# A change to a kernel

A Trainium2 kernel in raw Bass. Each change is traced through the code before it is run; then its result is given, and at the end why.

## The inputs

From the reference program:

~~~python
D_MODEL = 1024
BATCH = 1
SEQ = 512
DEPTH = 1
D_MIX = D_MODEL
POOL_WIDTH = D_MIX // 4
POOL_WINDOWS = (2, 4, 8, 16)
POOL_GROUP = POOL_WIDTH // len(POOL_WINDOWS)
ATT_WIDTH = D_MIX - POOL_WIDTH
HEAD_DIM = 64
N_ATT_HEADS = ATT_WIDTH // HEAD_DIM
DILATED_GROUPS = ((128, 1), (512, 4), (2048, 16))
ATT_BLOCK = 128
N_BUCKETS = 32
MAX_DISTANCE = 2048
N_EXPERTS = 32
TOP_K = 4
D_FF = D_MODEL
SWIGLU_LIMIT = 7.0
SWIGLU_ALPHA = 1.702
MOE_BLOCK = 128
RMS_EPS = 1e-5
NEG_INF = -1e30
kernel_name = 'hybrid_pool_dilated_attn_moe'
_drawn_inputs = setup_inputs
def setup_inputs(seed: int = 0) -> dict:
    key = jax.random.key(seed)
    ks = jax.random.split(key, 16)
    f32 = jnp.float32
    n_in = POOL_WIDTH + 3 * ATT_WIDTH
    nrm = lambda k, shape, scale: jax.random.normal(k, shape, f32) * scale
    return {
        'x': jax.random.normal(ks[0], (BATCH, SEQ, D_MODEL), f32),
        'norm1_g': 1.0 + nrm(ks[1], (DEPTH, D_MODEL), 0.05),
        'w_in': nrm(ks[2], (DEPTH, D_MODEL, n_in), D_MODEL ** -0.5),
        'pool_w': nrm(ks[3], (DEPTH, len(POOL_WINDOWS), POOL_GROUP, POOL_GROUP), POOL_GROUP ** -0.5),
        'pool_scale': 1.0 + nrm(ks[4], (DEPTH, POOL_WIDTH), 0.1),
        'rel_bias': nrm(ks[5], (N_BUCKETS, N_ATT_HEADS), 0.5),
        'w_out': nrm(ks[6], (DEPTH, D_MIX, D_MODEL), D_MIX ** -0.5),
        'norm2_g': 1.0 + nrm(ks[7], (DEPTH, D_MODEL), 0.05),
        'router_w': nrm(ks[8], (DEPTH, D_MODEL, N_EXPERTS), D_MODEL ** -0.5),
        'router_b': nrm(ks[9], (DEPTH, N_EXPERTS), 0.01),
        'w_gate_up': nrm(ks[10], (DEPTH, N_EXPERTS, D_MODEL, 2 * D_FF), D_MODEL ** -0.5),
        'b_gate_up': nrm(ks[11], (DEPTH, N_EXPERTS, 2 * D_FF), 0.02),
        'w_down': nrm(ks[12], (DEPTH, N_EXPERTS, D_FF, D_MODEL), D_FF ** -0.5),
        'b_down': nrm(ks[13], (DEPTH, N_EXPERTS, D_MODEL), 0.02),
        'final_g': 1.0 + nrm(ks[14], (D_MODEL,), 0.05),
    }
def setup_inputs(seed=0):
    import zlib
    import numpy as np
    out = dict(_drawn_inputs(seed))
    spreads = {}
    factors = {'b_gate_up': 5.538, 'b_down': 6.299}
    for name, (base, spread) in spreads.items():
        noise = np.random.default_rng([zlib.crc32(name.encode()), seed]).standard_normal(out[name].shape)
        drawn = base * np.exp(spread * noise) if base else spread * noise
        out[name] = __import__('jax').numpy.asarray(drawn.astype(out[name].dtype))
    for name, factor in factors.items():
        out[name] = (out[name] * factor).astype(out[name].dtype)
    return out
~~~

## The kernel

This version passes the check below. Parts that the changes do not touch are left out, as marked.

~~~python
import math
from contextlib import ExitStack
import concourse.bass as bass
import numpy as np
from concourse import mybir
F32 = mybir.dt.float32
F16 = mybir.dt.float16
I32 = mybir.dt.int32
U32 = mybir.dt.uint32
ALU = mybir.AluOpType
ACT = mybir.ActivationFunctionType
AX = mybir.AxisListType
P = 128
D = 1024
S = 512
TT = S // P
KT = D // P
# ... lines 18 to 27 left out
E = 32
# ... lines 29 to 34 left out
CH = 32
# ... lines 36 to 41 left out
UNIT = 2048
RING = 18
MIX_RING = 12
MIXR = KT * S + 64
# ... lines 46 to 58 left out
SOON = 2
# ... lines 60 to 64 left out
C_ID, C_TRI, C_ONE = 0, 128, 256
# ... lines 66 to 70 left out
C_PART = 467
# ... lines 72 to 82 left out
BSPLIT = 4
BPIECE = 5 * Q // BSPLIT
BSTEP = CH // BSPLIT
# ... lines 86 to 128 left out
def program(nc, x, w_in, w_out, norm1, norm2, final_g, rel_bias, pool_w, pool_scale, router_w,
# ... lines 130 to 135 left out
    with ExitStack() as ctx:
        def sb(name, shape, dt=F32):
            return ctx.enter_context(nc.sbuf_tensor(name, shape, dt))
        def sem(name):
            return ctx.enter_context(nc.semaphore(name))
        def psum(name, banks):
            return ctx.enter_context(nc.psum_tensor(name, [P, 512 * banks], F32))
        bank01, bank2, bank3, bank4, bank56, bank7 = (psum("bank01", 2), psum("bank2", 1), psum("bank3", 1),
                                                      psum("bank4", 1), psum("bank56", 2), psum("bank7", 1))
        bank = [bank01[:, 0:512], bank01[:, 512:1024], bank2, bank3, bank4, bank56[:, 0:512], bank56[:, 512:1024], bank7]
# ... lines 146 to 149 left out
        hT = sb("hT", [P, KT, S])
        mixr = arena[:, MIX_RING * UNIT:MIX_RING * UNIT + MIXR]
        mixT = mixr[:, 0:KT * S].rearrange("p (k s) -> p k s", k=KT)
        gain = sb("gain", [P, D])
        cst = sb("cst", [P, C_END])
        rw = sb("rw", [P, KT, E + 1])
        bias_row = sb("bias_row", [P, BPIECE])
        rb = sb("rb", [P, E])
        relb = sb("relb", [BUCKETS + 1, HEADS])
        pw = sb("pw", [P, 2, PG])
        pscale = sb("pscale", [P, 2])
        work = arena[:, MIX_RING * UNIT + MIXR:]
        warm = hT[:, KT - 1, :]
        ident = cst[:, C_ID:C_ID + P]
        tri_c = cst[:, C_TRI:C_TRI + P]
        ones = cst[:, C_ONE:C_ONE + P]
        st = sb("st", [P, 96])
        ssq, rstd = st[:, 0:4], st[:, 4:8]
        neg_max, row_sum, row_inv = st[:, 8:10], st[:, 10:12], st[:, 12:14]
        row_max = st[:, 14:16]
        eps = st[:, 16:17]
        gates, gsum, ginv = st[:, 20:36], st[:, 36:40], st[:, 40:44]
        lacking = st[:, 56:57]
        job_r, job_p, keep_s = st[:, 44:48], st[:, 48:48 + LISTS], st[:, 52:52 + LISTS]
        qk = work[:, 0:2048].rearrange("p (b w s) -> p b w s", b=2, w=2)
        v = work[:, 2048:5120].rearrange("p (t c) -> p t c", t=TT)
        prob = work[:, 5120:7680].rearrange("p (h n) -> p h n", h=2)
        probT = work[:, 7680:10240].rearrange("p (h n) -> p h n", h=2)
        btab = work[:, 10240:12288].rearrange("p (b h n) -> p b h n", b=2, h=2)
        hbuf = work[:, 5120:7168].rearrange("p (b d) -> p b d", b=2)
        sq_junk = work[:, 7680:8704]
        r_sb = work[0:HEADS, 8704:8704 + RLEN]
        sel_sb = work[0:BUCKETS + 1, 9344:9344 + RLEN]
# ... lines 183 to 188 stand in the diff
        topi = work[:, o + 160:o + 192].bitcast(U32).rearrange("p (t k) -> p t k", t=TT)
        topf = work[:, o + 192:o + 224].rearrange("p (t k) -> p t k", t=TT)
        sorting = work[:, o + 288:o + 288 + 2 * TT * TOPK]
        pairwise = work[:, o + 224:o + 224 + TT * TOPK * TOPK].rearrange("p (t j k) -> p t j k", t=TT, j=TOPK)
        chose = work[:, o + 224:o + 736].rearrange("p (t k e) -> p t k e", t=TT, k=TOPK)
        mask = work[:, o + 736:o + 800].bitcast(F16).rearrange("p (t e) -> p t e", t=TT)
        tri16 = work[:, 11568:11632].bitcast(F16)
        ones16 = work[:, 11632:11696].bitcast(F16)
        rank = work[:, o + 864:o + 992].rearrange("p (t e) -> p t e", t=TT)
        pos4 = work[:, o + 992:o + 1120].rearrange("p (t e) -> p t e", t=TT)
        cnt = work[:, o + 1120:o + 1152]
        nblk = work[:, o + 1152:o + 1184]
        tmp32 = work[:, o + 1184:o + 1216]
        blk_end = work[:, o + 1216:o + 1248]
        before = work[:, o + 1248:o + 1280]
        jcol = work[:, o + 1280:o + 1296]
        jdiag = work[:, 11696:11696 + ROWS * JOBS_MAX]
        over = work[:, o + 1296:o + 1296 + E * (BLOCKS - 1)].rearrange("p (e b) -> p e b", e=E)
        jobs_f = work[:, 9824:9824 + ROWS * JOBS_MAX].rearrange("p (r n) -> p r n", r=ROWS)
        jobs_i = sb("jobs_i", [P, ROWS, JOBS_MAX], I32)
        njobs_i = sb("njobs_i", [P, 8], I32)
        ahead = sb("ahead", [16, 2, 4])
        gu = work[:, 8128:9152].rearrange("p (b n) -> p b n", b=2)
        sg = work[:, 11568:12080].rearrange("p (b n) -> p b n", b=2)
        bt = gain[:, 0:4 * Q]
        bt_third = hT[:, 3, Q:2 * Q]
        act_q = [hT[:, 1, Q:2 * Q], work[:, 9152:9152 + Q]]
        yb_pair = hT[:, 6, :]
        yb_third = hT[:, 7, 0:Q]
        final_gain = ring[:, MIX_RING, 0:D]
# ... lines 219 to 229 left out
        hot = work[:, 10240:10240 + TT * LISTS * P // 2].bitcast(F16).rearrange("p (t n) -> p t n", t=TT)
        slot = work[:, 11264:11264 + LISTS * P // 2].bitcast(F16)
        pcol = work[:, 11520:11528].bitcast(F16)[:, 0:3 * TT].rearrange("p (t n) -> p t n", t=TT)
        idx_t = work[:, 11536:11536 + 2 * LISTS].rearrange("p (c n) -> p c n", c=LISTS)
        idx_g = work[:, 11552:11552 + NCH].bitcast(U32)
        idx_s = work[:, 11560:11560 + 2].bitcast(U32)
        xg = hT[:, 0:2, :].rearrange("p a (c n) -> p (a c) n", c=2)
        xT = hT[:, 2:4, :].rearrange("p a (c n) -> p (a c) n", c=2)
        aT_pair = hT[:, 4, :].rearrange("p (k c s) -> p k c s", k=KT, c=2)
        aT_third = hT[:, 5, 0:Q].rearrange("p (k s) -> p k s", k=KT)
# ... lines 240 to 245 left out
        ssq_done = sem("ssq_done")
        sqrt_done = sem("sqrt_done")
        router_scaled = sem("router_scaled")
        h_done = sem("h_done")
        tr_done = sem("tr_done")
        tr_act = sem("tr_act")
        tr_dve = sem("tr_dve")
        relb_one = sem("relb_one")
        r_mm, r_copied, r_out = sem("r_mm"), sem("r_copied"), sem("r_out")
        bt_in = [sem(f"bt_in{b}") for b in range(2)]
        proj_done = sem("proj_done")
        proj_act = sem("proj_act")
        u_pad = sem("u_pad")
        pooled = sem("pooled")
        poolmm = sem("poolmm")
        pool_out = sem("pool_out")
        score_done = sem("score_done")
        score_read = sem("score_read")
        negmax_done = sem("negmax_done")
        exp_done = sem("exp_done")
        inv_done = sem("inv_done")
        norm_done = sem("norm_done")
        pt_done = sem("pt_done")
        pt_dve, pt_act = sem("pt_dve"), sem("pt_act")
        pv_done = sem("pv_done")
        att_out = sem("att_out")
        op_done = sem("op_done")
        op_half, x2_half = sem("op_half"), sem("x2_half")
        h2_last, half_routed = sem("h2_last"), sem("half_routed")
        warm_set = sem("warm_set")
# ... lines 276 to 281 stand in the diff
        h2_out = [sem(f"h2_out{b}") for b in range(2)]
        lg_done, lg_copied = sem("lg_done"), sem("lg_copied")
        step = sem("step")
        mask_done = sem("mask_done")
        rank_mm, cnt_mm = sem("rank_mm"), sem("cnt_mm")
        jdiag_done, jobs_mm, jobs_done = sem("jdiag_done"), sem("jobs_mm"), sem("jobs_done")
        gate_in, gate_exp = sem("gate_in"), sem("gate_exp")
        xg_zero = sem("xg_zero")
        hot_done = sem("hot_done")
        idx_mm = sem("idx_mm")
        idx_done = sem("idx_done")
        gathered_first, gathered = [sem(f"gathered_first{c}") for c in range(NCH)], sem("gathered")
        x_done = sem("x_done")
        bias_zero, bias_in, bias_spread = sem("bias_zero"), sem("bias_in"), sem("bias_spread")
        gu_done = sem("gu_done")
        gu_read = sem("gu_read")
        gate_clamped, up_clamped = sem("gate_clamped"), sem("up_clamped")
        prod_done, sig_done = sem("prod_done"), sem("sig_done")
        actq_done, act_done = sem("actq_done"), sem("act_done")
        dn_done, third_done, y_done = sem("dn_done"), sem("third_done"), sem("y_done")
        scattered = sem("scattered")
        ranks_in = [sem(f"ranks_in{k}") for k in range(TOPK - 1)]
        last_in = [sem(f"last_in{t}") for t in range(TT)]
        sum_done, fin_done, out_done = sem("sum_done"), sem("fin_done"), sem("out_done")
        tail_scaled, tail_ready, tail_done = sem("tail_scaled"), sem("tail_ready"), sem("tail_done")
        pstep = sem("pstep")
# ... lines 308 to 313 stand in the diff
        @block.sync
        def _(sp):
            def groups_before(n):
                return V_GROUPS + 2 * max(n - V_UNITS, 0)
            def load_x(t):
                sp.dma_start(xs[:, t, :], xv[t]).then_inc(x_in[t], 16)
            load_x(0)
            sp.dma_start(cst[:, :], consts).then_inc(cst_in, 16)
            load_x(1)
            for n in range(PRE):
                if n >= MIX_RING:
                    sp.wait_ge(proj_done, groups_before(n - MIX_RING + 1))
                s = mix_slot(n)
                if n < IN_UNITS:
                    src = w_in[n]
                else:
                    a = (n - IN_UNITS) * 2 * P
                    src = w_out[a:a + 2 * P, :].rearrange("(k p) n -> p k n", p=P)
                dst = ring[:, s, :] if n < IN_UNITS else ring[:, s, :].rearrange("p (k n) -> p k n", k=2)
                sp.dma_start(dst, src).then_inc(mix_full[s], 16)
                if n < 2:
                    load_x(2 + n)
                if n == V_UNITS:
                    for dst, src in ((relb[0:BUCKETS, :], rel_bias), (sel_sb, selector), (rw[:, :, :], router_w),
                                     (rb[:, :], router_b[0].partition_broadcast(P)), (pw[:, :, :], pool_w),
                                     (pscale[:, :], pool_scale)):
                        sp.dma_start(dst, src).then_inc(small_in, 16)
            def ring_slot(half, u):
                return u + JOB_UNITS if half and u < HALF else u
            def wait_read(job, u, low=None):
                if u + 2 == KT:
                    sp.wait_ge(gu_done, low + AHEAD)
                elif u + 2 == JOB_UNITS:
# ... lines 347 to 413 left out
            last = more * 2 + 1
# ... lines 415 to 422 left out
            load_part(expert(last), last, 1, late, more * 2, counted(last))
# ... lines 424 to 443 left out
        def _(pe):
# ... lines 445 to 450 left out
            def transposes(src, groups, parts=range(2)):
                for g in parts:
                    if groups >= 2:
                        pe.wait_ge(tr_act if g == 0 else tr_dve, groups // 2)
                    for k in range(4):
                        mm = pe.transpose(bank[4 + g][:, k * P:(k + 1) * P],
                                          src[:, (4 * g + k) * P:(4 * g + k + 1) * P], ident)
# ... lines 458 to 468 left out
            def project_unit(unit):
                pe.wait_ge(mix_full[mix_slot(unit)], 16)
                for half in range(2):
                    w = ring[:, mix_slot(unit), :].rearrange("p (k n) -> p k n", k=KT)
                    b = projection_bank()
                    for k in range(KT):
                        mm = pe.matmul(b[:, :], w[:, k, half * P:(half + 1) * P], hT[:, k, :],
# ... lines 476 to 480 left out
            def project_values(t):
                pe.wait_ge(tr_act, t + 1)
                pe.wait_ge(tr_dve, t + 1)
                for g, units in enumerate((range(2), range(2, V_UNITS))):
                    b = projection_bank()
                    for n, unit in enumerate(units):
# ... lines 487 to 489 left out
                        for k in range(KT):
                            mm = pe.matmul(b[:, n * 256:(n + 1) * 256], hT[:, k, t * P:(t + 1) * P], w[:, k, :],
# ... lines 492 to 506 left out
            def flip(pr, i):
# ... lines 508 to 512 left out
                for h in range(2):
                    for kb in range(i + 1):
                        a = (tri(i) + kb) * P
                        mm = pe.transpose(bank[4 + h][:, kb * P:(kb + 1) * P], prob[:, h, a:a + P], ident)
# ... lines 517 to 531 left out
            def project_out(t, n, ks):
                b = bank[2 * (t % 2) + n][:, :]
                for k in ks:
                    s = mix_slot(IN_UNITS + k // 2)
                    if t == 0 and n == 0 and k % 2 == 0:
                        pe.wait_ge(mix_full[s], 16 * ((IN_UNITS + k // 2) // MIX_RING + 1))
                    c = (k % 2) * D + n * 512
                    mm = pe.matmul(b, mixT[:, k, t * P:(t + 1) * P], ring[:, s, c:c + 512],
                                   start=(k == 0), stop=(k == KT - 1))
                    if n == 1 and k == KT - 1:
                        mm.then_inc(op_done, 1)
                    elif t == TT - 1 and n == 0 and k == KT - 1:
                        mm.then_inc(op_half, 1)
                    elif t == TT - 1 and n == 1 and k % 2 == 1:
                        mm.then_inc(out_used, 1)
            def first_tile_parts():
# ... lines 548 to 550 left out
                for u in range(2 * (KT - 2)):
# ... lines 552 to 554 left out
                    project_out(0, n, range(k, k + 1))
                    if u % 3 == 2:
                        yield
            def second_tile_parts():
                pe.wait_ge(score_read, TT * PAIRS)
                for k in range(KT - 2):
                    for n in range(2):
                        project_out(1, n, range(k, k + 1))
# ... lines 563 to 565 left out
                for tile in range(2):
                    for n in range(2):
                        project_out(tile, n, range(KT - 2, KT - 1))
# ... lines 569 to 584 left out
                    ahead = project_unit(5 + it)
                else:
                    ahead = second_tile_parts() if it == PAIRS else first_tile_parts()
                for i in range(TT):
                    if it < PAIRS:
                        next(ahead)
                    if it >= 1:
                        flip(it - 1, i)
                    if it == PAIRS:
                        next(ahead)
                    if it < PAIRS:
                        if i == 0:
                            pe.wait_ge(proj_act, V_GROUPS + 2 + 2 + 2 * it)
                        scores(it, i)
                    if it >= 1:
                        values(it - 1, i)
                for _ in ahead:
                    pass
                if it in (1, 2):
                    m = it - 1
                    if m == 0:
                        pe.wait_ge(pooled, 4)
                    else:
                        pe.wait_ge(pool_out, 1)
                    for g in range(2):
                        r = slice(g * PG, (g + 1) * PG)
                        mm = pe.matmul(bank[7][r, :], pw[r, m, :], pa[r, m, 8:8 + S], start=True, stop=True)
                    mm.then_inc(poolmm, 1)
            def keep_warm(n, cols=512):
                for _ in range(n):
                    pe.matmul(bank[5][:, 0:cols], ident, cst[:, 0:cols], start=True, stop=True)
# ... lines 616 to 636 stand in the diff
            pe.wait_ge(pt_act, TT * PAIRS)
            for n in range(2):
                project_out(0, n, range(KT - 1, KT))
            for n in range(2):
                project_out(1, n, range(KT - 1, KT))
            pe.wait_ge(x2_done, 1)
            project_out(2, 0, range(KT))
            flip_h2(0)
# ... lines 645 to 650 stand in the diff
                    for u in range(t + 1):
                        mm = pe.matmul(b[:, t * E:(t + 1) * E], tri16 if u == t else ones16, mask[:, u, :],
                                       start=(u == 0), stop=(u == t))
                return mm
            def counts(tiles, b):
# ... lines 656 to 689 stand in the diff
                    for t in range(TT):
                        mm = pe.matmul(bank[7][:, 4 * c:4 * c + 3], hot[:, t, c * P:(c + 1) * P], pcol[:, t, :],
                                       start=(t == 0), stop=(t == TT - 1))
                mm.then_inc(idx_mm, 1)
            def job_table():
                pe.wait_ge(jdiag_done, 1)
                pe.matmul(bank[6][:, 0:ROWS * JOBS_MAX], ones, jdiag, start=True, stop=True).then_inc(jobs_mm, 1)
            def soon_gates(ks):
                for k in ks:
                    if k % 2 == 0:
                        pe.wait_ge(two_full[k // 2], 16)
                    w = ring[:, k, :].rearrange("p (g n) -> p g n", g=2)
                    for j in range(4):
                        pe.matmul(bank[0][j * CH:(j + 1) * CH, :].rearrange("p (g n) -> p g n", g=2),
                                  xT[:, 0, k * CH:(k + 1) * CH], w[:, :, j * Q:(j + 1) * Q],
                                  start=(k == 0), stop=False, tile_position=(0, j * CH))
            pe.wait_ge(x_first, 1)
            soon_gates(range(0, 3))
            pe.wait_ge(mask_done, TT)
            ranks(range(SOON, TT), bank[4]).then_inc(rank_mm, 1)
            counts(TT, bank[1][:, 0:E]).then_inc(cnt_mm, 1)
            soon_gates(range(3, 4))
            indices(0)
            soon_gates(range(4, KT - 1))
            pe.wait_ge(first_done, 1)
            first_chunks = pe.value_load(njobs_i[0:1, 7:8], min_val=LEAST, max_val=NCH)
            keep_warm(4)
            def run_job(job, half, chunks, low, first=False):
                full = job * 16 + 16
                def unit(u):
                    return ring[:, u + JOB_UNITS if half and u < HALF else u, :]
                def gate_step(c, k, freed=None):
                    w = unit(k).rearrange("p (g n) -> p g n", g=2)
                    for j in range(4):
                        mm = pe.matmul(bank[c][j * CH:(j + 1) * CH, :].rearrange("p (g n) -> p g n", g=2),
                                       xT[:, c, k * CH:(k + 1) * CH], w[:, :, j * Q:(j + 1) * Q],
                                       start=(k == 0), stop=(k == KT - 1), tile_position=(0, j * CH))
                    if k == KT - 1:
                        mm.then_inc(gu_done, 1)
                    elif freed or (c == 0 and freed is None):
# ... lines 730 to 735 left out
                def down_third(k):
                    w = unit(KT + k // 2)[:, (k % 2) * D:(k % 2 + 1) * D]
                    for j in range(4):
                        mm = pe.matmul(bank[4][j * CH:(j + 1) * CH, 0:Q], aT_third[:, k, :], w[:, j * Q:(j + 1) * Q],
                                       start=(k == 0), stop=(k == KT - 1), tile_position=(0, j * CH))
                    if k == KT - 1:
                        mm.then_inc(dn_done, 1)
                def down_pair(k):
                    w = unit(KT + k // 2)[:, (k % 2) * D:(k % 2 + 1) * D]
                    for g in range(2):
                        mm = pe.matmul(bank[3][g * 2 * CH:(g + 1) * 2 * CH, :],
                                       aT_pair[:, k].rearrange("p c s -> p (c s)"), w[:, g * 2 * Q:(g + 1) * 2 * Q],
                                       start=(k == 0), stop=(k == KT - 1), tile_position=(0, g * 2 * CH))
# ... lines 749 to 763 left out
                def gate_units(ks):
                    for k in ks:
# ... lines 766 to 805 left out
            def tail_part(t, by, rows, first, last):
                for a in range(2):
                    c = slice(a * D // 2, (a + 1) * D // 2)
                    mm = pe.matmul(tail[t][:, c], by, rows[:, c], start=first, stop=last)
                return mm
            pe.wait_ge(tail_scaled, 1)
            for n, t in enumerate(tail):
                pe.wait_ge(tail_ready, n + 1)
                tail_part(t, ident, xs[:, t, :], True, False)
# ... lines 815 to 822 left out
        def _(act):
# ... lines 824 to 832 left out
            def copy_h(t):
                act.wait_ge(tr_done, 2 * t + 1)
                act.activation(hT[:, 0:4, t * P:(t + 1) * P], bank[4][:, :].rearrange("p (k s) -> p k s", k=4),
                               ACT.Copy).then_inc(tr_act, 1)
# ... lines 837 to 846 left out
            def copy_group(dst, width, scale=1.0):
# ... lines 848 to 850 left out
                act.activation(dst, bank[n % 2][:, 0:width], ACT.Copy, scale=scale).then_inc(proj_act, 1)
# ... lines 852 to 865 left out
            for it in range(PAIRS + 1):
                for i in range(TT):
                    if it + 1 < PAIRS and i == 1:
                        copy_q(it + 1)
                    if it + 1 < PAIRS and i == 3:
                        copy_k(it + 1)
                    if it >= 1:
                        n = TT * (it - 1) + i
                        act.wait_ge(pt_done, n + 1)
                        a = tri(i) * P
                        act.activation(probT[:, 1, a:a + (i + 1) * P], bank[5][:, 0:(i + 1) * P], ACT.Copy)\
                            .then_inc(pt_act, 1)
                    if it < PAIRS:
                        n = TT * it + i
                        act.wait_ge(negmax_done, n + 1)
                        a = tri(i) * P
                        for h in range(2):
                            pv = prob[:, h, a:a + (i + 1) * P]
                            act.activation(pv, pv, ACT.Exp, bias=neg_max[:, h:h + 1],
                                           accum_out=row_sum[:, h:h + 1]).then_inc(exp_done, 1)
                if it in (1, 2):
                    act.wait_ge(poolmm, it)
                    act.activation(mixT[:, it - 1, :], bank[7][:, :], ACT.Copy, scale=pscale[:, it - 1:it])\
                        .then_inc(pool_out, 1)
                if it >= 1:
                    act.wait_ge(pv_done, it)
                    act.activation(mixT[:, 1 + it, :], bank[6][:, :], ACT.Copy).then_inc(att_out, 1)
            def copy_h2(t):
                act.wait_ge(tr_done, 2 * (TT + t) + 1)
                act.activation(hT[:, 0:4, t * P:(t + 1) * P], bank[4][:, :].rearrange("p (k s) -> p k s", k=4),
                               ACT.Copy).then_inc(tr_act, 1)
            def sum_squares2(t):
                act.wait_ge(x2_done, t + 1)
                act.wait_ge(ssq_done, TT + t)
# ... lines 900 to 913 stand in the diff
            act.wait_ge(bias_zero, 1)
            load_bias(0)
            act.wait_ge(gate_in, 1)
            act.activation(gates, gates, ACT.Exp).then_inc(gate_exp, 1)
            act.wait_ge(jobs_done, 2)
            njobs = act.value_load(njobs_i[0:1, 1:2], min_val=E, max_val=JOBS_MAX - 2)
            with act.Fori(0, njobs) as job:
                e = act.value_load(jobs_i[0:1, 0, bass.ds(job + 1, 1)], min_val=0, max_val=E - 1)
                chunks = act.value_load(jobs_i[0:1, 2, bass.ds(job, 1)], min_val=LEAST, max_val=NCH)
                low = act.value_load(jobs_i[0:1, 3, bass.ds(job + 1, 1)], min_val=4, max_val=COUNT_MAX)
                def sigmoid(c):
                    act.wait_ge(gate_clamped, low + (AHEAD - c))
                    act.activation(sg[:, c % 2, :], gu[:, c % 2, 0:Q], ACT.Sigmoid, scale=ALPHA)\
                        .then_inc(sig_done, 1)
                act.wait_ge(bias_spread, job + 1)
                load_bias(e)
                with act.If(chunks > 2):
                    sigmoid(2)
                sigmoid(1)
                sigmoid(0)
            total = act.value_load(jobs_i[0:1, 3, bass.ds(njobs, 1)], min_val=4, max_val=COUNT_MAX)
            act.wait_ge(bias_in, njobs * 16 + 16)
            act.wait_ge(gu_done, total + AHEAD)
            act.dma_start(final_gain, final_g.partition_broadcast(P)).then_inc(gain_in, 16)
            act.activation(st[:, 18:19], eps, ACT.Sqrt).then_inc(table_in, 1)
            for t in range(TT):
                if t in tail:
                    act.wait_ge(tail_done, t - 1)
                else:
                    act.wait_ge(sum_done, t + 1)
# ... lines 944 to 948 left out
        def _(pool):
            steps = [0]
            def link(ins):
                ins.then_inc(pstep, 1)
                steps[0] += 1
                pool.wait_ge(pstep, steps[0])
# ... lines 955 to 999 left out
            soon_token = pool.to_reg(SOON * P * 4 - 1)
# ... lines 1001 to 1007 left out
            pool.wait_ge(lg_done, SOON)
            pool.memset(xg[:, 0, :], 0.0).then_inc(early_zero, 1)
            for n in range(SOON):
                pool.wait_ge(h2_out[n], 16)
            pool.wait_ge(early_zero, 1)
            pool.wait_ge(early_idx, 1)
            pool.indirect_dma_start(xg[:, 0, :], None, h2_rows[0:SOON * P * 4, :],
# ... lines 1015 to 1047 left out
        def _(dve):
            steps = [0]
            def link(ins):
                ins.then_inc(step, 1)
                steps[0] += 1
                dve.wait_ge(step, steps[0])
# ... lines 1054 to 1067 left out
            def copy_h(t, phase):
                dve.wait_ge(tr_done, 2 * (phase * TT + t + 1))
                dve.tensor_copy(hT[:, 4:8, t * P:(t + 1) * P], bank[5][:, :].rearrange("p (k s) -> p k s", k=4))\
                    .then_inc(tr_dve, 1)
# ... lines 1072 to 1086 left out
                    dve.wait_ge(norm_done, 2 * n)
                dve.reciprocal(row_inv, row_sum).then_inc(inv_done, 1)
            for it in range(PAIRS + 1):
                for i in range(TT):
                    n = TT * it + i
                    if 0 < n <= TT * PAIRS:
                        invert(n - 1)
                    if it >= 1:
                        dve.wait_ge(pt_done, TT * (it - 1) + i + 1)
                        a = tri(i) * P
                        dve.tensor_copy(probT[:, 0, a:a + (i + 1) * P], bank[4][:, 0:(i + 1) * P])\
                            .then_inc(pt_dve, 1)
                    if it < PAIRS:
                        dve.wait_ge(score_done, n + 1)
                        if i == 0:
                            dve.wait_ge(bt_in[it % 2], 16 * (it // 2 + 1))
                        a = tri(i) * P
                        for h in range(2):
                            ins = dve.tensor_tensor_reduce(prob[:, h, a:a + (i + 1) * P], bank[2 + h][:, 0:(i + 1) * P],
                                                           btab[:, it % 2, h, 0:(i + 1) * P][:, ::-1], 1.0, -3e38,
                                                           ALU.add, ALU.max, row_max[:, h:h + 1])
                        ins.then_inc(score_read, 1)
                        dve.wait_ge(score_read, n + 1)
                        dve.tensor_scalar(neg_max, row_max, -1.0, None, ALU.mult).then_inc(negmax_done, 1)
            iota = cst[:, C_IOTA:C_IOTA + E]
            tok = cst[:, C_TOK:C_TOK + TT * TOPK].rearrange("p (t k) -> p t k", t=TT)
            for c in range(NCH):
                entry = cst[:, C_SLOT + c * CH:C_SLOT + (c + 1) * CH].unsqueeze(1)
                link(dve.tensor_copy(slot.rearrange("p (c j s) -> p c j s", c=LISTS, j=4)[:, c],
                                     entry.broadcast_to([P, 4, CH])))
                if c < 2:
# ... lines 1118 to 1134 stand in the diff
                    ins = dve.tensor_tensor(part, bank[2 * (t % 2) + n][:, :], part, ALU.add)
                    if n == 1:
                        ins.then_inc(x2_done, 1)
                    elif last:
                        ins.then_inc(x2_half, 1)
            def norm2(t):
                dve.wait_ge(sqrt_done, TT + t + 1)
                link(dve.reciprocal(rstd[:, t:t + 1], rstd[:, t:t + 1]))
                if t == 0:
                    dve.wait_ge(gain_in, 32)
                norm(t, 1)
            def choose_top(t):
                dve.wait_ge(lg_done, t + 1)
                dve.scalar_tensor_tensor(logits[:, t, :], logit_bank(t), rstd[:, t:t + 1], rb[:, :],
                                         ALU.mult, ALU.add).then_inc(lg_copied, 1)
                dve.wait_ge(lg_copied, t + 1)
                link(dve.max(top[:, t, :], logits[:, t, :]))
                link(dve.max_index(topi[:, t, :], top[:, t, :], logits[:, t, :]))
            def choose_mask(t, n=1):
                shape = [P, n, TOPK, E]
                link(dve.tensor_tensor(chose[:, t:t + n], iota.unsqueeze(1).unsqueeze(1).broadcast_to(shape),
                                       topi[:, t:t + n, 0:TOPK].unsqueeze(3).broadcast_to(shape), ALU.is_equal))
                by_expert = chose[:, t:t + n].rearrange("p t k e -> p t e k")
                with nc.allow_low_precision(reason="sums of one 1 at the most"):
                    dve.tensor_reduce(mask[:, t:t + n, :], by_expert, AX.X, ALU.add).then_inc(mask_done, n)
            def choose_place(t):
                dve.wait_ge(mask_done, t + 1)
                link(dve.tensor_tensor_scan(pos4[:, t, :], ones[:, 0:E], mask[:, t, :], -1.0, ALU.mult, ALU.add))
                link(dve.tensor_scalar(pos4[:, t, :], pos4[:, t, :], 4.0, tok[:, t, 0:1], ALU.mult, ALU.add))
            def choose(t):
                choose_top(t)
                choose_mask(t)
                choose_place(t)
# ... lines 1168 to 1189 left out
                link(dve.tensor_scalar(job_r[:, a:b], rank[:, a:b, 0], back, float(FAR), ALU.subtract, ALU.add))
                dve.tensor_copy(pcol[:, a:b, 1], pos4[:, a:b, 0])
                for t in range(a, b):
                    ins = dve.tensor_scalar(hot[:, t, :], slot, job_r[:, t:t + 1], None, ALU.is_equal)
                ins.then_inc(done, 1)
            def flip_x(c, done=None):
                ins = dve.transpose(xT[:, c, :], xg[:, c, :].rearrange("p (i k) -> p k i", k=KT))
                if done is not None:
                    ins.then_inc(done, 1)
            def flip_first(c):
                dve.wait_ge(gathered_first[c], 16)
                flip_x(c, x_first)
            residual(0)
            norm2(0)
            residual(1)
            copy_h(0, 1)
            norm2(1)
            residual(2)
            copy_h(1, 1)
            norm2(2)
            choose(0)
            choose(1)
            dve.wait_ge(early_ranked, 1)
            rank_tiles(0, SOON, bank[1])
            first_columns(0, SOON, 0.0, early_hot)
            link(dve.tensor_scalar(lacking, bank[1][:, SOON * E:SOON * E + 1], float(CH), 0.0, ALU.subtract, ALU.min))
            copy_h(2, 1)
            dve.wait_ge(early_mm, 1)
            link(dve.tensor_copy(job_p[:, 0:1], bank[6][:, P + 2:P + 3]))
            link(dve.scalar_tensor_tensor(idx_t[:, 0, 0:1], job_p[:, 0:1], float(-SKIP), bank[6][:, P:P + 1],
# ... lines 1220 to 1234 stand in the diff
            dve.wait_ge(cnt_mm, 1)
            link(dve.tensor_copy(cnt, bank[1][:, 0:E]))
            link(dve.tensor_tensor(cnt[:, 0:1], cnt[:, 0:1], lacking, ALU.subtract))
            dve.tensor_scalar(rank[:, SOON:TT, 0], rank[:, SOON:TT, 0], lacking, None, ALU.subtract)
            dve.tensor_scalar(njobs_i[:, 7:8], cnt[:, 0:1], float(LEAST * CH), float(LEAST), ALU.is_gt, ALU.add)\
                .then_inc(first_done, 1)
            job_rows(0, link)
            shape = [P, E, BLOCKS - 1]
            link(dve.tensor_tensor(over, cnt.unsqueeze(2).broadcast_to(shape),
                                   cst[:, C_LIMITS:C_LIMITS + BLOCKS - 1].unsqueeze(1).broadcast_to(shape), ALU.is_gt))
            link(dve.tensor_reduce(nblk, over, AX.X, ALU.add))
            link(dve.tensor_tensor(nblk, nblk, cst[:, C_LATER:C_LATER + E], ALU.add))
            link(dve.tensor_tensor_scan(blk_end, ones[:, 0:E], nblk, 0.0, ALU.mult, ALU.add))
            part = cst[:, C_PART:C_PART + 1]
            link(dve.tensor_scalar(before, blk_end, part, 0.0, ALU.is_le, ALU.add, accum_out=jcol[:, 0:1]))
            link(dve.tensor_tensor_reduce(tmp32, before, nblk, 1.0, 0.0, ALU.mult, ALU.add, jcol[:, 1:2]))
            link(dve.tensor_scalar(jcol[:, 0:1], jcol[:, 0:1], float(E - 1), cst[:, C_FIRST:C_FIRST + 1],
                                   ALU.min, ALU.add))
            link(dve.tensor_scalar(tmp32, iota, jcol[:, 0:1], None, ALU.is_equal))
            link(dve.tensor_tensor_reduce(tmp32, tmp32, cnt, 1.0, 0.0, ALU.mult, ALU.add, jcol[:, 2:3]))
            flip_first(1)
            link(dve.tensor_scalar(jcol[:, 3:4], jcol[:, 1:2], part, float(-JT), ALU.subtract, ALU.mult))
            link(dve.tensor_scalar(jcol[:, 6:7], jcol[:, 0:1], 2.0, float(JT), ALU.is_lt, ALU.mult))
            link(dve.tensor_scalar(jcol[:, 3:4], jcol[:, 3:4], jcol[:, 6:7], 0.0, ALU.add, ALU.max))
            link(dve.tensor_tensor(jcol[:, 4:5], jcol[:, 2:3], jcol[:, 3:4], ALU.subtract))
            link(dve.tensor_scalar(jcol[:, 5:6], jcol[:, 4:5], float(LEAST * CH), float(LEAST), ALU.is_gt, ALU.add))
            flip_first(2)
            before_j, after_j = cst[:, C_BEFORE:C_BEFORE + JOBS_MAX], cst[:, C_AFTER:C_AFTER + JOBS_MAX]
            for n, (sums, col) in enumerate(((ident[:, 0:JOBS_MAX], 0), (ident[:, 0:JOBS_MAX], 3),
                                             (ident[:, 0:JOBS_MAX], 5), (before_j, 5), (after_j, 5))):
# ... lines 1265 to 1291 left out
            link(dve.tensor_reduce(place, pairwise, AX.X, ALU.add))
# ... lines 1293 to 1295 left out
            dve.tensor_reduce(gv, pairwise, AX.X, ALU.add).then_inc(gate_in, 1)
# ... lines 1297 to 1299 left out
            def begin_job(job, link_job):
# ... lines 1301 to 1305 left out
                last = [(BSPLIT - 1) * BSTEP] * CH
                dve.stream_shuffle(bt[:, 4 * Q - (BPIECE - Q):], bias_row[:, 0:BPIECE - Q], last)
                dve.stream_shuffle(bt_third, bias_row[:, BPIECE - Q:], last).then_inc(bias_spread, 1)
# ... lines 1309 to 1380 left out
            link_end(dve.tensor_reduce(gsum, gv, AX.X, ALU.add))
# ... lines 1382 to 1389 left out
            for t in tail:
                for k in range(1, TOPK):
                    ins = dve.tensor_scalar(tail_diag(t, k), ident, gv[:, t, k:k + 1], None, ALU.mult)
# ... lines 1393 to 1415 left out
def kernel(x, norm1_g, w_in, pool_w, pool_scale, rel_bias, w_out, norm2_g, router_w, router_b,
# ... lines 1417 to 1426 left out
    units = np.stack([u.reshape(KT, P, 256).transpose(1, 0, 2).reshape(P, UNIT) for u in units])
# ... lines 1428 to 1452 left out
~~~

## The check

Each version is built for the chip and then run in the instruction-level simulator with its race detector on. The run must end, and the outputs must be finite and agree with the reference within bounds. A version can fail by a data race, a semaphore race, a deadlock, NaN or inf, wrong values, a read of memory that it has not written, or a refusal by the build. The simulator fills memory that was never written with NaN and refuses most reads of bytes that still belong to an earlier tile. The race detector takes semaphore waits and drains, with what follows from them, as order. Queue order serves between TensorE's matmuls and transposes, except in the row-tile case below; on another engine it does not order a compute instruction's write after an earlier compute instruction's read, whatever the distance. It also counts as data races, when nothing orders them, two engines on one PSUM bank and 32-partition quadrant, reads included; two matmuls from different row tiles of one tiling mode into one bank and quadrant; and two Pool instructions in which different Q7 cores both read or both write the same 16 partitions, the cores being counted from each operand's start partition. A wait on an engine's compute instruction covers its earlier compute instructions. Most reads of SBUF or PSUM bytes last written under another tensor's name are refused, padding included.

## Change 1, to the kernel above

~~~diff
--- before.py
+++ after.py
@@ -183,6 +183,8 @@
         pa = mixr[:, 1024:1024 + 1040].rearrange("p (m s) -> p m s", m=2)
         pb = mixr[:, 2064:2064 + 1040].rearrange("p (m s) -> p m s", m=2)
         pc = mixr[:, 3104:3104 + 1040].rearrange("p (m s) -> p m s", m=2)
+        part = work[:, 7168:7168 + 2 * P].rearrange("p (b s) -> p b s", b=2)
+        stack = work[:, 7424:7424 + E]
         o = 8704
         logits = work[:, o:o + 128].rearrange("p (t e) -> p t e", t=TT)
         top = work[:, o + 128:o + 160].rearrange("p (t k) -> p t k", t=TT)
@@ -276,6 +278,7 @@
         early_ranked, early_hot, early_mm, early_idx = (sem("early_ranked"), sem("early_hot"), sem("early_mm"),
                                                         sem("early_idx"))
         early_zero = sem("early_zero")
+        route_done, part_copied = sem("route_done"), sem("part_copied")
         first_done, x_first = sem("first_done"), sem("x_first")
         out_used = sem("out_used")
         x2_done = sem("x2_done")
@@ -308,6 +311,8 @@
         waited_sp, waited_pool, waited_dve = sem("waited_sp"), sem("waited_pool"), sem("waited_dve")
         def logit_bank(t):
             return bank[6][:, t * E:(t + 1) * E] if t < TT - 1 else bank[7][:, 0:E]
+        def part_bank(t):
+            return bank[7][:, P:2 * P] if t < TT - 1 else bank[1][:, 2 * P:3 * P]
         def mix_slot(n):
             return (n + MIX_RING - IN_UNITS + KT) % MIX_RING
         block = ctx.enter_context(nc.Block())
@@ -616,21 +621,25 @@
             def flip_h2(t):
                 pe.wait_ge(x2_done, t + 1)
                 transposes(xs[:, t, :], 2 * (TT + t))
-            def route(t, ks=range(KT)):
-                if ks[0] == 0:
-                    pe.wait_ge(tr_act, TT + t + 1)
-                    pe.wait_ge(tr_dve, TT + t + 1)
-                    if t == 0:
-                        pe.wait_ge(router_scaled, 1)
-                    elif t < TT - 1:
-                        pe.wait_ge(lg_copied, t)
-                for k in ks:
-                    mm = pe.matmul(logit_bank(t), hT[:, k, t * P:(t + 1) * P], rw[:, k, 0:E],
-                                   start=(k == 0), stop=(k == KT - 1))
+            def route(t):
+                pe.wait_ge(tr_act, TT + t + 1)
+                pe.wait_ge(tr_dve, TT + t + 1)
+                if t == 0:
+                    pe.wait_ge(router_scaled, 1)
+                for k in range(KT):
+                    j = k % 4
+                    mm = pe.matmul(part_bank(t)[j * E:(j + 1) * E, :], rw[:, k, 0:E], hT[:, k, t * P:(t + 1) * P],
+                                   start=(k < 4), stop=(k >= 4), tile_position=(0, j * E))
                     if t == TT - 1 and k == KT // 2 - 1:
                         mm.then_inc(half_routed, 1)
-                if k == KT - 1:
-                    mm.then_inc(lg_done, 1)
+                mm.then_inc(route_done, 1)
+            def merge(t):
+                pe.wait_ge(part_copied, t + 1)
+                if 0 < t < TT - 1:
+                    pe.wait_ge(lg_copied, t)
+                if t == SOON:
+                    pe.wait_ge(early_idx, 1)
+                pe.matmul(logit_bank(t), part[:, t % 2, :], stack, start=True, stop=True).then_inc(lg_done, 1)
             pe.wait_ge(pool_out, 2)
             pe.wait_ge(att_out, PAIRS)
             pe.wait_ge(pt_dve, TT * PAIRS)
@@ -645,6 +654,7 @@
             project_out(2, 1, range(KT))
             route(0)
             flip_h2(1)
+            merge(0)
             pe.wait_ge(x2_done, 2)
             def ranks(tiles, b):
                 for t in tiles:
@@ -656,34 +666,43 @@
                 for t in range(tiles):
                     mm = pe.matmul(b, ones16, mask[:, t, :], start=(t == 0), stop=(t == tiles - 1))
                 return mm
-            def out_step(k):
+            last = TT - 1
+            def out_step(k, n):
+                project_out(last, n, range(k, k + 1))
+            for k in range(2):
                 for n in range(2):
-                    project_out(3, n, range(k, k + 1))
-            out_step(0)
-            out_step(1)
+                    out_step(k, n)
             route(1)
-            out_step(2)
+            out_step(2, 0)
+            merge(1)
+            out_step(2, 1)
+            flip_h2(2)
+            out_step(3, 0)
+            out_step(3, 1)
             pe.wait_ge(mask_done, SOON)
             pe.wait_ge(x2_done, SOON + 1)
             ranks(range(SOON), bank[1])
             counts(SOON, bank[1][:, SOON * E:(SOON + 1) * E]).then_inc(early_ranked, 1)
-            flip_h2(2)
-            out_step(3)
-            last = TT - 1
+            for k in range(KT // 2, KT - 2):
+                out_step(k, 0)
             pe.wait_ge(early_hot, 1)
             for t in range(SOON):
                 mm = pe.matmul(bank[6][:, P:P + 3], hot[:, t, 0:P], pcol[:, t, :], start=(t == 0), stop=(t == SOON - 1))
             mm.then_inc(early_mm, 1)
-            project_out(last, 0, range(KT // 2, KT))
-            project_out(last, 1, range(KT // 2, KT - 1))
+            for k in range(KT - 2, KT):
+                out_step(k, 0)
+            route(2)
+            out_step(KT // 2, 1)
+            merge(2)
+            out_step(KT // 2 + 1, 1)
+            out_step(KT // 2 + 2, 1)
             pe.wait_ge(x2_half, 1)
             transposes(xs[:, last, :], 2 * (TT + last), range(1))
-            project_out(last, 1, range(KT - 1, KT))
-            route(2, range(KT // 2))
+            out_step(KT - 1, 1)
             pe.wait_ge(x2_done, TT)
             transposes(xs[:, last, :], 2 * (TT + last), range(1, 2))
-            route(2, range(KT // 2, KT))
             route(last)
+            merge(last)
             def indices(job):
                 pe.wait_ge(hot_done, job + 1)
                 for c in range(LISTS):
@@ -900,14 +919,21 @@
                 square(xs[:, t, :], TT + t)
                 act.wait_ge(ssq_done, TT + t + 1)
                 root(TT + t, 1)
+            def copy_part(t):
+                act.wait_ge(route_done, t + 1)
+                act.activation(part[:, t % 2, :], part_bank(t), ACT.Copy).then_inc(part_copied, 1)
             sum_squares2(0)
             sum_squares2(1)
             copy_h2(0)
+            copy_part(0)
             sum_squares2(2)
             copy_h2(1)
+            copy_part(1)
             copy_h2(2)
+            copy_part(2)
             copy_h2(3)
             sum_squares2(3)
+            copy_part(3)
             def load_bias(e):
                 act.dma_start(bias_row[0:P:BSTEP, :], biases[bass.ds(e * 4 * BSPLIT, 4 * BSPLIT), :])\
                     .then_inc(bias_in, 16)
@@ -1118,17 +1144,18 @@
                     link(dve.tensor_copy(slot.rearrange("p (l g c s) -> p l g c s", l=LISTS, g=2, c=2)[:, PAIR, :, c],
                                          entry.broadcast_to([P, 2, CH])))
             dve.wait_ge(small_in, 16 * 6)
+            link(dve.tensor_reduce(stack, ident.rearrange("p (j e) -> p e j", e=E), AX.X, ALU.add))
             dve.tensor_tensor(rw[:, :, 0:E], rw[:, :, 0:E], rw[:, :, E:E + 1].broadcast_to([P, KT, E]), ALU.mult)\
                 .then_inc(router_scaled, 1)
             dve.tensor_copy(tri16, tri_c)
             link(dve.tensor_copy(ones16, ones))
             link(dve.tensor_copy(pcol[:, :, 0], cst[:, C_TOK4:C_TOK4 + TT]))
             link(dve.tensor_scalar(pcol[:, :, 2], cst[:, C_TOK4:C_TOK4 + TT], 0.0, 1.0, ALU.mult, ALU.add))
-            def residual(t):
+            def residual(t, parts=range(2)):
                 last = t == TT - 1
                 if not last:
                     dve.wait_ge(op_done, t + 1)
-                for n in range(2):
+                for n in parts:
                     if last:
                         dve.wait_ge(op_done if n else op_half, t + 1 if n else 1)
                     part = xs[:, t, n * 512:(n + 1) * 512]
@@ -1220,15 +1247,13 @@
                                           ALU.mult, ALU.add))
             dve.tensor_scalar(idx_g[:, 0:1], idx_t[:, 0, 0:1], cst[:, C_SKIPJ:C_SKIPJ + 1], None, ALU.add)\
                 .then_inc(early_idx, 1)
-            residual(3)
+            residual(3, range(1))
+            choose(2)
+            residual(3, range(1, 2))
             flip_first(0)
             copy_h(3, 1)
             norm2(3)
-            choose_top(2)
-            choose_top(3)
-            choose_mask(2, 2)
-            choose_place(2)
-            choose_place(3)
+            choose(3)
             dve.wait_ge(rank_mm, 1)
             rank_tiles(SOON, TT, bank[4])
             first_columns(SOON, TT, lacking, hot_done)
~~~

### Trace

1. Hunks in order.
 - Views: `part` = work[7168:7424], two [P,128] buffers. `stack` = work[7424:7456].
 - New semaphores `route_done`, `part_copied`. `part_bank(t)` = bank 7 columns 128:256 for t<3, bank 1 columns 256:384 for t=3.
 - PE: `route` swaps operands, uses four column tiles, loses its `lg_copied` wait. `merge` is added.
 - PE order: tile 3's projection is split by (k, n), `flip_h2(2)` moves up, `route(2)` becomes whole.
 - ACT: `copy_part(0..3)`.
 - DVE: the reduce into `stack`, `residual(3)` split in two, `choose(2)` between the halves, then `choose(3)`.

2. Arithmetic. Is the routing sum whole? For k=0..7, j=k%4, so quadrant j gets k=j with start and k=j+4 with stop. Output [32,128] = rw[:,k,0:E].T @ hT[:,k,tile]. A start clears only its bank and quadrant, so the four open groups do not disturb each other. `stack[p,e]` sums ident[p, 32j+e] over j, which is 1 where p%32==e. `merge` gives out[token,e] = sum over j of part[32j+e, token]: the full logits, [128,32]. All 128 partitions of `part` are written before use. Values agree up to fp32 rounding.

3. Legality. Column tile (0, 32j) matches output partitions 32j, as `soon_gates` does with the same fp32 kind of operands. `merge` reads SBUF on both sides and writes PSUM. ACT reads PSUM and writes SBUF. `tensor_reduce` reads a strided SBUF view in fp32. The inner `part = xs[...]` is local to `residual`, and `part = cst[...]` is local to the DVE block, which never needs the new view.

4. First write of `stack`. work[7424:7456] is prob[:,1,1024:1056], used by block row i=3. DVE's last trip waits `pt_done >= TT*(PAIRS-1)+4`, after the last transposes of prob; those follow the exponent and normalisation. The write comes later on DVE. `link` plus `router_scaled`, awaited in `route(0)`, puts it before `merge(0)`.

5. `part` slots. `copy_part(2)` rewrites slot 0 after `route_done >= 3`. `merge(0)` stands before `route(2)` on PE, and MATMULs complete in program order as the Trainium skill's TensorE page states, so the read has ended. `copy_part(3)` has the same relation to `merge(1)`.

6. Bank 7. `route(0)` follows `pool_out >= 2`. `route(1)` follows `merge(0)`, which waited `part_copied >= 1`. `route(2)` follows `merge(1)` with count 2. `merge(3)` writes columns 0:32 after `part_copied >= 4`; ACT's earlier read of bank 7 is inside that count.

7. Bank 1 for tile 3. Early ranks and counts there are read by `rank_tiles(0, SOON, bank[1])` and `lacking`. `route(3)` waits `tr_dve >= 8`, from `copy_h(3,1)`, later on DVE than both reads. After ACT's copy, the final counts need `mask_done >= 4`, downstream of `lg_done` 4. No two engines meet there.

8. Bank 6, with the removed wait. `merge(1)` waits `lg_copied >= 1`, `merge(2)` waits 2. Early index columns 128:131 are read by DVE before `early_idx`; `merge(2)` waits for it. The early index matmul itself follows `early_hot`, which comes after choose(1)'s read of bank 6. That closes both directions.

9. Does `merge(1)` deadlock? It needs choose(0), which on DVE follows norm2(2). residual(2) needs `op_done` 3, issued before `route(0)`. copy_h(1,1) needs `flip_h2(1)`, issued before `merge(0)`. norm2(2) needs `sum_squares2(2)`, which on ACT follows `copy_part(0)` and hence `route_done` 1, already given. `part_copied` 2 then needs copy_h2(1) and `route(1)`. No cycle.

10. Second stretch. `flip_h2(2)` has groups=12 and waits both copy counts at 6: tile 1's copies. PE then gives `early_ranked`, DVE gives `early_hot`, and copy_h(2,1) precedes its `early_mm` wait. `route(2)` needs `tr_dve` 7, supplied. `merge(2)` needs `early_idx`, given before residual(3). DVE takes `op_half` from k=7,n=0, gives `x2_half`, and waits `lg_done` 3 in choose(2); `merge(2)` does not depend on that wait. PE then finishes k=7,n=1 for `op_done` 4.

11. Projection coverage. n=0: 0,1,2,3,4,5,6,7. n=1: 0,1,2,3, then 4,5,6,7. Each pair occurs once. `out_used` rises at n=1, k=1,3,5, each after n=0 of the same k, so a freed w_out slot is really read. DVE reads bank 2 while PE writes bank 3 only. `x2_done >= 2` still protects banks 2 and 3 from residual(1).

12. hT reuse. The Pool memset of xg[:,0,:] overwrites hT[:,0,0:256] after `lg_done >= SOON`. `lg_done` 2 now comes from `merge(1)`, after `route(0)` and `route(1)`. `flip_first(0)` writes hT[:,2,0:256], also tiles 0 and 1 only. `half_routed` still fires at k=3 of tile 3, after k=0..3 are read, and completion is in order.

13. Selection. Single `choose_mask` calls give `mask_done` 3 and 4, the same total of 4; `choose_place` waits t+1. rstd for tile 2 is ready from norm2(2). PE waits only 2 and 4.

14. Later owner of the new bytes. The ring has 18*2048=36864 columns and work starts at 24576+4160=28736, so slot 17 is work[6080:8128] and covers `part` and `stack`. Does the load into slot 17 wait for `merge(3)`? Sync lines 347 to 413 are left out. That load must already wait for hbuf's second buffer (6144:7168, tile 3) and for `sq_junk` from 7680. A wait on tile 3's h2 write alone would not order `merge(3)`, since `sqrt_done` precedes `copy_part(3)`; a wait on `lg_done` 4 or anything after it would. The deciding line is unseen, so this remains a risk and no finding.

15. Tail of ACT. `copy_h2(3)` waits `tr_done` 15 from the half transpose. `sum_squares2(3)` needs `x2_done` 4, given by residual's second half, which needs no tile 3 routing. `copy_part(3)` then needs `route_done` 4, whose copies, `copy_h2(3)` on ACT and `copy_h(3,1)` on DVE, do not wait for `copy_part(3)`. `merge(3)` gives `lg_done` 4 and choose(3) proceeds.

16. Weighing. Printed lines show correct values, complete ordering over banks 1, 6 and 7, and no wait cycle. The riskiest visible access is `merge(2)` into bank 6, closed by `pe.wait_ge(early_idx, 1)` with `lg_copied`. The remaining danger is a data race between the slot 17 load and `merge(3)`, which would hang on an unseen wait. The forecast is a pass, with a data race as the main alternative.

Verdict before the run: it passes the check (chance of passing: 66 in 100).

### Result

The version passed the check. It also gave the right result on a Trainium2 chip.

## Why change 1 passed

A near version failed with a data race:

~~~text
PsumBankConflict: PSUM bank conflict (core 0): PE WRITE(bank56) and the earlier DVE READ(bank56) both use PSUM bank 6, partitions 0-31, and nothing orders them: the earlier instruction is DVE instruction #233 and engine PE is only synchronized with DVE instructions through #231.
[cut]
~~~

From that version to this one:

~~~diff
--- before.py
+++ after.py
@@ -638,4 +638,6 @@
                 if 0 < t < TT - 1:
                     pe.wait_ge(lg_copied, t)
+                if t == SOON:
+                    pe.wait_ge(early_idx, 1)
                 pe.matmul(logit_bank(t), part[:, t % 2, :], stack, start=True, stop=True).then_inc(lg_done, 1)
             pe.wait_ge(pool_out, 2)
~~~

The place most easily broken is PSUM bank 6. `merge(2)` writes `bank[6][:, 64:96]` on all 128 partitions. DVE also reads early index results from `bank[6][:, P + 2:P + 3]` and `bank[6][:, P:P + 1]`. The other waits do not cover those reads: `lg_copied` at 2 comes from `choose(1)`, and `tr_dve` at 7 comes from `copy_h(2, 1)`. Both stand before `dve.wait_ge(early_mm, 1)` and the two reads.

The line that keeps it right is `pe.wait_ge(early_idx, 1)` under `if t == SOON:`. `early_idx` rises on the DVE `tensor_scalar` after both linked reads.

The near version lacks only that wait. Its message has a PE write and an earlier DVE read of bank 6, with PE synchronized through #231 and the read at #233. The write is likely `merge(2)`, and #233 likely one of the two index reads; the message does not name the lines.

In the kernel before the change, `route(2, range(KT // 2))` stood after `pe.wait_ge(x2_half, 1)`. `residual(3)` gives that after the index reads. The change moves tile 2's bank 6 write ahead of it.

The deciding rule, from the check's text and the message, is that two engines on one bank and quadrant need order even at different columns. The Trainium skill's PSUM page says the same collision is a hardware error.

The trace in hindsight. Step 8 decided it: it pairs `merge(2)` with `early_idx` and `lg_copied`, though it does not say that the earlier `x2_half` order was lost. Step 11 is false in "PE writes bank 3 only". During DVE's read of bank 2, PE may also run `route(2)` into bank 7 and `merge(2)` into bank 6, and it starts bank 4 after `x2_half`. Bank 2 itself is untouched, so the conclusion holds. Step 14 rested on left-out sync lines; its sums recount (work from 28736, slot 17 at work[6080:8128]). The clean run settles that doubt for the race detector: no race between that load and `merge(3)` was reported. Step 4 also leaned on the unprinted `tri` and `pt_done` lines.

To carry over. When a PE write to a shared PSUM bank moves earlier, list every other engine's read of any column of that bank, and check that a remaining wait covers each read that the old, later wait had covered.
